# A change to a kernel

A Trainium2 kernel in Tile. Each change is traced through the code before it is run; then its result is given, and at the end why.

## The inputs

From the reference program:

~~~python
D_MODEL = 1024
BATCH = 1
SEQ = 1024
DEPTH = 2
NORM_EPS = 1e-6
GDN_HEADS = 4
GDN_HEAD_DIM = 128
GDN_WIDTH = GDN_HEADS * GDN_HEAD_DIM
GDN_CHUNK = 64
CONV_WIDTH = 4
GDN_COLS = 4 * GDN_WIDTH + 2 * GDN_HEADS
RWKV_HEADS = 8
RWKV_HEAD_DIM = 64
RWKV_WIDTH = RWKV_HEADS * RWKV_HEAD_DIM
DECAY_LORA = 64
AAA_LORA = 64
GATE_LORA = 128
RWKV_COLS = 3 * RWKV_WIDTH + DECAY_LORA + AAA_LORA + GATE_LORA
RWKV_GN_EPS = 64e-5
MIX_WIDTH = GDN_WIDTH + RWKV_WIDTH
LRU_WIDTH = D_MODEL
LRU_BLOCKS = 4
LRU_BLOCK = LRU_WIDTH // LRU_BLOCKS
LRU_C = 8.0
D_FF = -(-8 * D_MODEL // (3 * 256)) * 256
kernel_name = 'hybrid_gdn_rwkv7_rglru_block'
~~~

The reference program's inputs, by name, type and shape:

~~~text
x: float32 [1, 1024, 1024]
c: float32 [1, 1024]
norm_pre: float32 [2, 2, 1024]
norm_post: float32 [2, 2, 1024]
ada_w: float32 [2, 2, 1024, 3072]
ada_b: float32 [2, 2, 3072]
ffn_w_gate: float32 [2, 1024, 2816]
ffn_w_up: float32 [2, 1024, 2816]
ffn_w_down: float32 [2, 2816, 1024]
mix_w_in: float32 [1, 1024, 3848]
mix_w_out: float32 [1, 1024, 1024]
gdn_conv_w: float32 [1, 4, 1536]
gdn_a_log: float32 [1, 4]
gdn_dt_bias: float32 [1, 4]
gdn_norm_w: float32 [1, 128]
rwkv_mu: float32 [1, 1792]
rwkv_w0: float32 [1, 512]
rwkv_w2: float32 [1, 64, 512]
rwkv_a0: float32 [1, 512]
rwkv_a2: float32 [1, 64, 512]
rwkv_g2: float32 [1, 128, 512]
rwkv_k_k: float32 [1, 512]
rwkv_k_a: float32 [1, 512]
rwkv_r_k: float32 [1, 8, 64]
rwkv_ln_w: float32 [1, 512]
rwkv_ln_b: float32 [1, 512]
lru_w_in: float32 [1, 1024, 2048]
lru_conv_w: float32 [1, 4, 1024]
lru_conv_b: float32 [1, 1024]
lru_wa: float32 [1, 4, 256, 256]
lru_ba: float32 [1, 1024]
lru_wx: float32 [1, 4, 256, 256]
lru_bx: float32 [1, 1024]
lru_lambda: float32 [1, 1024]
lru_w_out: float32 [1, 1024, 1024]
~~~

## The kernel

This version passes the check below. Parts that the changes do not touch are left out, as marked.

~~~python
import math
from contextlib import ExitStack
from itertools import chain
import numpy as np
import concourse.bass as bass
import concourse.tile as tile
from concourse import mybir
from concourse._compat import with_exitstack
F32 = mybir.dt.float32
F32R = mybir.dt.float32r
F16 = mybir.dt.float16
BF16 = mybir.dt.bfloat16
AF = mybir.ActivationFunctionType
ALU = mybir.AluOpType
PSUM = bass.MemoryType.PSUM
DRAM = bass.MemoryType.DRAM
T, D, DFF = 1024, 1024, 2816
TH = 512
KD = D // 128
NF = DFF // 128
NORM_EPS = 1e-6
GN_EPS = 64e-5
EXPM05 = math.exp(-0.5)
MIX0 = 14
COUNTS = ((33, 24, 13), (25, 28, 25))
PARTS = ((0, 1), (1, 1), (2, 1))
PRE = 0
F_BANKS = ("mm", "mm", "es", "sb", "sa", "sa", "sa", "sb")
M_BANKS = ("mm", "mm", "es", "sa", "mm", "mm", "es", "sa")
G_TAGS = ("p",) * 6 + ("s1",) * 4 + ("cy",) * 6 + ("ar",) * 2 + ("s2",) * 2 + ("e",) * 2
NC32 = 832
G_LEVELS = 7
R_LEVELS = 6
NC16 = 128 + 64 + G_LEVELS * 128 + R_LEVELS * 64 + 512
def make_constants():
    p = np.arange(128)[:, None]
    f = np.arange(128)[None, :]
    f64 = np.arange(64)[None, :]
    q = p % 64
    ident = (p == f)
    ones = np.ones((128, 128))
    blk = (p // 64 == f // 64)
    incl = (p <= f)
    below = (p > f)
    bk = np.concatenate([q < f64, q <= f64], 1)
    i64 = (q == f64)
    reset = np.broadcast_to(np.arange(512)[None, :] % 64 != 0, (128, 512))
    parts = [ident, ones, blk, incl, below, bk, i64]
    lev = [ident, i64]
    for n in range(G_LEVELS):
        s = 1 << n
        lev.append((p // (2 * s) == f // (2 * s)) & ((p // s) % 2 == 1) & ((f // s) % 2 == 0))
    for n in range(R_LEVELS):
        s = 1 << n
        lev.append((q // (2 * s) == f64 // (2 * s)) & ((f64 // s) % 2 == 1) & ((q // s) % 2 == 0))
    return np.concatenate([np.asarray(a, np.float32) for a in parts + lev + [reset]], 1)
class Block:
    def __init__(self, ctx, tc, a, out, dbg=None):
        self.ctx, self.tc, self.nc, self.a, self.out = ctx, tc, tc.nc, a, out
        self.dbg = dbg or {}
        self.n = 0
        self.run()
    def nm(self, s):
        self.n += 1
        return f"{s}_{self.n}"
    def pool(self, name, space=None):
        if space is None:
            return self.ctx.enter_context(self.tc.tile_pool(name=name, bufs=1))
        return self.ctx.enter_context(self.tc.tile_pool(name=name, bufs=1, space=space))
    def t(self, tag, shape, dt=F32, bufs=None):
        return self.pools[tag][0].tile(list(shape), dt, name=self.nm(tag), tag=tag, bufs=bufs or self.pools[tag][1])
    def tags(self, pool, **bufs):
        for k, b in bufs.items():
            self.pools[k] = (pool, b)
    def mm(self, out, lhsT, rhs, start=True, stop=True):
        self.nc.tensor.matmul(out, lhsT=lhsT, rhs=rhs, start=start, stop=stop)
    def tr(self, out, in_, n=128):
        self.nc.tensor.transpose(out, in_, self.ident[:n, :n])
    def act(self, out, in_, func, bias=0.0, scale=1.0, accum_out=None):
        if accum_out is not None:
            return self.nc.scalar.activation(out, in_, func, bias=bias, scale=scale, accum_out=accum_out)
        return self.nc.scalar.activation(out, in_, func, bias=bias, scale=scale)
    def split(self, full, tag, eng=None):
        hi, lo = self.pair(tag)
        self.nc.vector.tensor_copy(hi, full)
        (eng or self.nc.vector).tensor_tensor(lo, full, hi, ALU.subtract)
        return hi, lo
    def rsqrt(self, ps, scale, eps_col, tag="e"):
        n = ps.shape[-1]
        s = self.t(tag, [128, n])
        self.act(s, ps, AF.Identity, bias=eps_col, scale=scale)
        y = self.t(tag, [128, n])
        self.act(y, s, AF.Abs_reciprocal_sqrt)
        q = self.t(tag, [128, n])
        self.act(q, y, AF.Square)
        self.nc.vector.scalar_tensor_tensor(s, s, -0.5, q, ALU.mult, ALU.mult)
        self.nc.vector.scalar_tensor_tensor(q, s, 1.5, y, ALU.add, ALU.mult)
        return q
    def load_w(self, w, c0, nk=KD, n=128, tag=None):
        nc = self.nc
        step = 512 // n
        out = []
        for k0 in range(0, nk, step):
            m = min(step, nk - k0)
            wf = self.t("wf", [128, step, n])[:, :m]
            nc.sync.dma_start(wf, w[k0 * 128:(k0 + m) * 128, c0:c0 + n].rearrange("(k p) c -> p k c", p=128))
            wh = self.t(tag or "wh", [128, step, n], F32R)[:, :m]
            wl = self.t(tag or "wl", [128, step, n], F32R)[:, :m]
            nc.scalar.copy(wh, wf)
            (nc.gpsimd if self.pool_lo else nc.vector).tensor_tensor(wl, wf, wh, ALU.subtract)
            out += [(wh[:, k], wl[:, k]) for k in range(m)]
        return out
    def now(self, steps):
        while True:
            try:
                next(steps)
            except StopIteration as e:
                return e.value
    def part(self, kind, steps):
        while True:
            try:
                next(steps)
            except StopIteration as e:
                return e.value
            yield kind
    def gemm_fm(self, ps, w, xs):
        self.now(self.gemm_steps(ps, w, xs))
    def gemm_steps(self, ps, w, xs):
        nk = len(xs)
        for k in range(nk):
            (wh, wl), (xh, xl) = w[k], xs[k]
            self.mm(ps, wh, xh, start=(k == 0), stop=False)
            self.mm(ps, wh, xl, start=False, stop=False)
            self.mm(ps, wl, xh, start=False, stop=(k == nk - 1))
            yield
    def run(self):
        nc, a = self.nc, self.a
        self.pools = {}
        self.bg = iter(())
        self.pool_lo = False
        self.c = self.pool("const")
        main = self.pool("main")
        self.tags(main, wf=2, wh=3, wl=3, ht=16, yx=9, sm1=6, ss=8, e=8, jk=1)
        psum = self.pool("psum", PSUM)
        self.tags(psum, mm=2, es=1, sa=3, sb=2)
        x1, x2, x3, mT = [self.dram(n) for n in ("x1", "x2", "x3", "mT")]
        with ExitStack() as self.ctx:
            self.tags(self.pool("start"), a0=6, k0=12, k1=1)
            self.setup_columns()
            xs = self.normed(a["x"][0], 0, True)
            hs, AB = self.first_h(xs)
            self.setup_constants()
            self.mixer_params(a["mix_w_in"][0])
        with ExitStack() as self.ctx:
            self.tags(self.pool("work"), p=12, ar=2, s1=8, h16=6, cy=12, s2=4, ch=6, sg=2, gp=4, st=2, gb=2, ad=3, egc=3,
                      **{f"S{i}": 1 for i in range(8)})
            hs, AB, late = self.mixer(a["x"][0], x1, mT, hs, AB)
            self.layers(hs, AB, x1, x2, x3, late)
    def pair(self, tag):
        if tag == "ar":
            u = self.t(tag, [128, 2, 512], F32R)
            return u[:, 0], u[:, 1]
        return self.t(tag, [128, 512], F32R), self.t(tag, [128, 512], F32R)
    def tick(self, n=1):
        for _ in range(n):
            next(self.bg, None)
    def drain(self):
        for _ in self.bg:
            pass
    def dram(self, name):
        return self.ctx.enter_context(self.tc.tile_pool(name="d" + name, bufs=1, space=DRAM)).tile([T, D], F32, name=name)
    def setup_constants(self):
        nc, a, c = self.nc, self.a, self.c
        k16 = c.tile([128, NC16], F16, name="k16")
        for j in range(0, NC16, 512):
            n = min(512, NC16 - j)
            st = self.t("k0", [128, 512])
            nc.sync.dma_start(st[:, :n], a["consts"][:, NC32 + j:NC32 + j + n])
            nc.vector.tensor_copy(k16[:, j:j + n], st[:, :n])
        self.id16 = k16[:, 0:128]
        self.i64h = k16[:, 128:192]
        self.glev = [k16[:, 192 + 128 * n:320 + 128 * n] for n in range(G_LEVELS)]
        o = 192 + 128 * G_LEVELS
        self.reset = k16[:, NC16 - 512:]
        self.rlev = [k16[:, o + 64 * n:o + 64 * n + 64] for n in range(R_LEVELS)]
    def setup_columns(self):
# ... lines 187 to 190 left out
        k32 = c.tile([128, 448], F32, name="k32")
        nc.sync.dma_start(k32[:, 0:128], a["consts"][:, 0:128])
        nc.sync.dma_start(k32[:, 128:448], a["consts"][:, 512:NC32])
        kr = c.tile([128, 384], F32R, name="kr")
# ... lines 195 to 202 left out
        sc = c.tile([128, 8], F32, name="sc")
        self.act(sc, pcc[:, 0:8], AF.Silu)
        self.sc = sc
        s1 = self.t("k0", [128, 128])
        nc.scalar.dma_start(s1[0:32], rows(a["norm_pre"], "l s (k p) -> (l s k) p", p=128))
        nc.scalar.dma_start(s1[32:128], rows(a["ada_b"], "l s (k p) -> (l s k) p", p=128))
        s2 = self.t("k0", [128, 128])
        spec = [("rwkv_mu", "o (k p) -> (o k) p", 14), ("rwkv_w0", "o (k p) -> (o k) p", 4),
                ("rwkv_a0", "o (k p) -> (o k) p", 4), ("rwkv_k_k", "o (k p) -> (o k) p", 4),
# ... lines 212 to 216 left out
        for name, pat, n in spec:
            src = a[name].rearrange("o (k h) d -> (o k) (h d)", h=2) if pat is None else rows(a[name], pat, p=128)
            nc.scalar.dma_start(s2[r:r + n], src)
            off[name] = r
            r += n
# ... lines 222 to 228 left out
        pc = self.t("mm", [128, 512])
        self.tr(pc[:, 0:128], s1)
        self.tr(pc[:, 128:128 + r], s2[:r], r)
        self.tr(pc[:, 256:256 + r3], s3[:r3], r3)
        cols = c.tile([128, 384], F32, name="cols")
# ... lines 234 to 240 left out
        dv = c.tile([128, 64], F32, name="dv")
# ... lines 242 to 256 left out
    def softplus_rest(self, y, n):
        nc, ts = self.nc, self.nc.vector.tensor_scalar
        d = self.t("sm1", [128, n])
        ts(d, y, 2.0, 0.0, ALU.add, ALU.add)
        nc.vector.reciprocal(d, d)
        z = self.t("sm1", [128, n])
        nc.vector.tensor_tensor(z, y, d, ALU.mult)
        z2 = self.t("sm1", [128, n])
        nc.vector.tensor_tensor(z2, z, z, ALU.mult)
        ts(d, z2, 2.0 / 17, 2.0 / 15, ALU.mult, ALU.add)
# ... lines 267 to 271 left out
    def softplus(self, x, n):
        nc = self.nc
        y = self.t("sm1", [128, n])
        self.act(y, x, AF.Abs)
        self.act(y, y, AF.Exp, scale=-1.0)
        l = self.softplus_rest(y, n)
        nc.vector.scalar_tensor_tensor(l, x, 0.0, l, ALU.max, ALU.add)
        return l
    def first_h(self, xs):
        nc = self.nc
        ab = self.c.tile([128, 32], F32, name="ab00")
        A, B = ab[:, 16:24], ab[:, 0:8]
        sums = {}
        def columns(cb):
# ... lines 286 to 288 left out
            for k0 in range(0, KD, 4):
                st = self.t("a0", [128, 4, 512])
                nc.sync.dma_start(st, self.a["ada_w"][0, 0][k0 * 128:(k0 + 4) * 128, cb * 512:(cb + 1) * 512].rearrange("(k p) c -> p k c", p=128))
                for k in range(k0, k0 + 4):
                    if k in (1, 3, 5):
                        self.mm(pr[0:1], self.sc[:, k:k + 1], st[:, k - k0], start=(k == 1), stop=(k == 5))
                    else:
                        self.ada_add(acc, st[:, k - k0], k)
            self.act(row[0:1], pr[0:1], AF.Copy)
            sums[cb] = acc, row
        def rest(cb):
            acc, row = sums.pop(cb)
            self.ada_sum(ab, acc, cb, 0, 0, row)
        part = lambda n: self.to_h(xs, A, B, range(4 * n, 4 * n + 4), ("mm", "sb"), True)
        for cb in (2, 0, 3):
            columns(cb)
# ... lines 305 to 310 left out
        return hs + part(1), (A, B)
    def ada_add(self, acc, st, k):
        nc = self.nc
        if k == 0:
            nc.vector.tensor_scalar(acc, st, self.sc[:, 0:1], 0.0, ALU.mult, ALU.add)
        else:
            nc.vector.scalar_tensor_tensor(acc, st, self.sc[:, k:k + 1], acc, ALU.mult, ALU.add)
    def ada_sum(self, ab, acc, cb, l, s, row=None):
        nc = self.nc
        nb = self.adab(l, s)
        ps = self.t("es", [128, 512])
        for m in range(4):
            self.mm(ps[:, m:m + 1], acc[:, m * 128:(m + 1) * 128], self.ones[:, 0:1], stop=row is None)
            if row is not None:
                self.mm(ps[:, m:m + 1], row[0:1, m * 128:(m + 1) * 128], self.ones[0:1, 0:1], start=False)
        nc.vector.tensor_tensor(ab[:, cb * 4:cb * 4 + 4], ps[:, 0:4], nb[:, cb * 4:cb * 4 + 4], ALU.add)
        if cb in (2, 3):
            o = 4 * cb - 8
            nc.vector.scalar_tensor_tensor(ab[:, 16 + o:20 + o], ab[:, 8 + o:12 + o], 1.0, self.pre(l, s)[:, o:o + 4], ALU.add, ALU.mult)
    def ada_steps(self, l, s, tag, blocks, res, gtag):
        nc, a = self.nc, self.a
        w = a["ada_w"][l, s]
        if 0 in blocks:
            ab = self.c.tile([128, 32], F32, name=f"ab{l}{s}")
        res["G"] = []
        for cb in blocks:
            acc = self.t(tag, [128, 512])
            for k in range(KD):
                st = self.t(tag, [128, 512])
                nc.sync.dma_start(st, w[k * 128:(k + 1) * 128, cb * 512:(cb + 1) * 512])
                self.ada_add(acc, st, k)
                yield
            if cb < 4:
                self.ada_sum(ab, acc, cb, l, s)
                if cb == 3:
                    res["A"], res["B"] = ab[:, 16:24], ab[:, 0:8]
            else:
                ps = self.t("es", [128, 512])
                o = (cb - 4) * 512
                br = self.t(tag, [128, 512])
                nc.sync.dma_start(br[0:1], a["ada_b"][l, s:s + 1, 2048 + o:2560 + o])
                nc.vector.tensor_tensor(acc[0:1], acc[0:1], br[0:1], ALU.add)
                self.mm(ps, self.ones, acc)
                wp = self.t(tag, [128, 512])
                nc.sync.dma_start(wp, a["norm_post"][l, s, o:o + 512].partition_broadcast(128))
                g = self.t(gtag, [128, 512])
                nc.vector.tensor_tensor(g, ps, wp, ALU.mult)
                res["G"].append(g)
            yield
    def load_x(self, x, t, tag="yx"):
        out = []
        for j in range(2):
            u = self.t(tag, [128, 512])
            self.nc.sync.dma_start(u, x[t * 128:(t + 1) * 128, j * 512:(j + 1) * 512])
            out.append(u)
        return out
    def rstd(self, ss):
        nc = self.nc
        r = self.t("sm1", [128, 1])
        nc.vector.tensor_tensor(r, ss[:, 0:1], ss[:, 1:2], ALU.add)
        nc.vector.tensor_scalar(r, r, 1.0 / D, NORM_EPS, ALU.mult, ALU.add)
        nc.gpsimd.tensor_tensor(r, r, self.mhalf[:, 0:1], ALU.pow)
        return r
    def square_sum(self, x, col):
        self.act(self.t("jk", [128, 512], BF16), x, AF.Square, accum_out=col)
    def normed(self, x, h, by_act=False):
        nc = self.nc
        xs = []
        for t in range(4):
            u = self.load_x(x, 4 * h + t)
            ss = self.t("sm1", [128, 2])
            for j in range(2):
                self.square_sum(u[j], ss[:, j:j + 1])
            r = self.rstd(ss)
            for j in range(2):
                if by_act:
                    self.act(u[j], u[j], AF.Copy, scale=r)
                else:
                    nc.vector.tensor_scalar(u[j], u[j], r, 0.0, ALU.mult, ALU.add)
            xs.append(u)
        return xs
    def to_h(self, xs, A, B, ks=range(KD), banks=("mm",), spread=False):
        nc = self.nc
        hs = []
        for k in ks:
            ps = self.t(banks[k % len(banks)], [128, 512])
            for t in range(4):
                self.tr(ps[:, t * 128:(t + 1) * 128], xs[t][k // 4][:, (k % 4) * 128:(k % 4) * 128 + 128])
            full = self.t("e", [128, 512])
            self.act(full, ps, AF.Identity, bias=B[:, k:k + 1], scale=A[:, k:k + 1])
            hs.append(self.split(full, "ht", nc.gpsimd if spread and k % 2 else None))
        return hs
    def prenorm(self, x, h, A, B):
        return self.to_h(self.normed(x, h), A, B)
    def down(self, lhs, w, h, x_in, x_out, Gb, banks, xtag="yx", last=False):
        nc = self.nc
        nk = w.shape[0] // 128
        ss = [self.t("ss", [128, 2]) for _ in range(4)]
        ys = [[None, None] for _ in range(4)]
        xs = None
        def prod(ps, g, w, t, k):
            (gh, gl), (wh, wl) = g, w
            sl = slice(t * 128, (t + 1) * 128)
            self.mm(ps, gh[:, sl], wh, start=(k == 0), stop=False)
            self.mm(ps, gh[:, sl], wl, start=False, stop=False)
            self.mm(ps, gl[:, sl], wh, start=False, stop=(k == nk - 1))
        def scaled(t, half):
            self.square_sum(ps[t], ss[t][:, half:half + 1])
            y = self.t("yx", [128, 512])
            nc.vector.tensor_tensor(y, ps[t], Gb[half], ALU.mult)
            ys[t][half] = y
        def finish(t):
            r = self.rstd(ss[t])
            xt = xs[t] if xs else self.load_x(x_in, 4 * h + t)
            for j in range(2):
                nc.vector.scalar_tensor_tensor(xt[j], ys[t][j], r, xt[j], ALU.mult, ALU.add)
                nc.sync.dma_start(x_out[(4 * h + t) * 128:(4 * h + t + 1) * 128, j * 512:(j + 1) * 512], xt[j])
        for half in range(2):
            ps = [self.t(banks[4 * half + t], [128, 512]) for t in range(4)]
            tail = []
            for k in range(nk):
                g = lhs(k)
                self.tick()
                in_tail = last and half == 1 and k >= nk - 7
                wp, = self.load_w(w[k * 128:(k + 1) * 128], half * 512, 1, 512, "ht" if in_tail else None)
                if in_tail:
                    tail.append((k, g, wp))
                else:
                    for t in range(4):
                        prod(ps[t], g, wp, t, k)
                if half == 1 and xtag != "yx" and k == min(nk - 1, 8):
                    xs = [self.load_x(x_in, 4 * h + t, xtag) for t in range(4)]
            for t in range(4):
                for k, g, wp in tail:
                    prod(ps[t], g, wp, t, k)
                scaled(t, half)
                if tail:
                    finish(t)
        if not last:
            for t in range(4):
                finish(t)
    def ffn(self, l, h, hs):
        nc, a = self.nc, self.a
        gs = []
        for f in range(NF):
            pg = self.t("mm", [128, 512])
            self.gemm_fm(pg, self.load_w(a["ffn_w_gate"][l], 128 * f), hs)
            pu = self.t("sa", [128, 512])
            self.gemm_fm(pu, self.load_w(a["ffn_w_up"][l], 128 * f), hs)
            g = self.t("e", [128, 512])
            self.act(g, pg, AF.Silu)
            nc.vector.tensor_tensor(g, pu, g, ALU.mult)
            gs.append(self.split(g, G_TAGS[f]))
            self.tick()
        return gs, a["ffn_w_down"][l]
    def lru(self, h, hs):
        nc, a = self.nc, self.a
        tt, stt, ts = nc.vector.tensor_tensor, nc.vector.scalar_tensor_tensor, nc.vector.tensor_scalar
        w = a["lru_w_in"][0]
        col = self.col
        E = lambda: self.t("e", [128, 512])
        if h == 0:
            n = self.t("sm1", [128, 8])
            ts(n, col["lru_lambda"], -1.0, 0.0, ALU.mult, ALU.add)
            sp = self.softplus(n, 8)
            self.cp = self.c.tile([128, 32], F32, name="cp")
# ... lines 477 to 480 left out
            self.carry = self.c.tile([128, 8], F32, name="carry")
        def branch(b):
            out = []
            for m in (2 * b, 2 * b + 1):
                ps = self.now(self.proj(w, 1024 + 128 * m, hs))
                cv = self.with_tail(ps, m, h)
                y = self.conv(ps, cv, lambda j: col["lru_conv_w"][:, 8 * j + m:8 * j + m + 1], col["lru_conv_b"][:, m:m + 1], "cy")
                out.append((y, self.split(y, "s1")))
            return out
        ys = []
        nxt = branch(0)
        for b in range(4):
# ... lines 493 to 497 left out
            for i, m in enumerate(ms):
                for out, wn, o2 in ((rs, "lru_wa", 16), (gs, "lru_wx", 24)):
                    ps = self.t("sa", [128, 512])
                    self.gemm_fm(ps, self.load_w(a[wn][0, b], 128 * i, 2), xp)
                    o = E()
                    self.act(o, ps, AF.Tanh, scale=0.5, bias=self.cp[:, o2 + m:o2 + m + 1])
                    out.append(o)
            zs = []
            for i, m in enumerate(ms):
                z = self.t("cy", [128, 512])
                ps = self.now(self.proj(w, 128 * m, hs))
                self.act(z, ps, AF.Square, scale=0.044715 ** 0.5)
                stt(z, z, 1.0, ps, ALU.add, ALU.mult)
                self.act(z, z, AF.Tanh, scale=(2 / math.pi) ** 0.5)
                stt(z, z, 1.0, ps, ALU.add, ALU.mult)
                zs.append(z)
            for i, m in enumerate(ms):
                stt(xb[i], gs[i], 1.0, xb[i], ALU.add, ALU.mult)
                self.act(gs[i], rs[i], AF.Exp, scale=self.cp[:, m:m + 1], bias=self.cp[:, m:m + 1])
                self.act(rs[i], rs[i], AF.Tanh, scale=self.cp[:, 8 + m:9 + m], bias=self.cp[:, 8 + m:9 + m])
            for r, g in zip(rs, gs):
                stt(r, g, 1.0, r, ALU.add, ALU.mult)
                stt(g, r, 2.0, r, ALU.add, ALU.mult)
                self.act(g, g, AF.Sqrt, scale=-1.0)
            for i, m in enumerate(ms):
                r, g = rs[i], gs[i]
                stt(xb[i], xb[i], 0.5, g, ALU.mult, ALU.mult)
                ts(r, r, 1.0, 0.0, ALU.add, ALU.add)
                nc.vector.tensor_tensor_scan(g, r, xb[i], 0.0 if h == 0 else self.carry[:, m:m + 1], ALU.mult, ALU.add)
                if h == 0:
                    nc.vector.tensor_copy(self.carry[:, m:m + 1], g[:, 511:512])
                stt(g, g, 0.5, zs[i], ALU.mult, ALU.mult)
                ys.append(self.split(g, "p" if m < 6 else "ar"))
        return ys, a["lru_w_out"][0]
    def layers(self, hs, AB, x1, x2, x3, late):
        out = self.out[0]
        subs = [(lambda h, hs: self.ffn(0, h, hs), x1, x2), (self.lru, x2, x3), (lambda h, hs: self.ffn(1, h, hs), x3, out)]
        ids = [(0, 1), (1, 0), (1, 1)]
        res = [dict() for _ in subs]
        for n, (body, x_in, x_out) in enumerate(subs):
            if n == 0:
                self.bg = chain(self.ada_steps(0, 1, "ad", (4, 5), res[0], "st"), self.ada_steps(1, 0, "ad", range(6), res[1], "gb"))
            else:
                self.bg = self.ada_steps(*ids[n + 1], "ad", range(6), res[n + 1], "st") if n + 1 < len(subs) else iter(())
            for h in range(2):
                self.pool_lo = n == 1
                gs, wd = body(h, hs)
                self.pool_lo = False
                if h == 0:
                    late()
                    hs = self.prenorm(x_in, 1, *AB)
                elif n + 1 < len(subs):
                    self.drain()
                    AB = res[n + 1]["A"], res[n + 1]["B"]
                    hs = self.prenorm(x_out, 0, *AB)
                self.down(lambda k: gs[k], wd, h, x_in, x_out, res[n]["G"], F_BANKS if n or h else F_BANKS[4:] + F_BANKS[:4],
                          "p", n + 1 == len(subs) and h == 1)
                late = lambda: None
    def mixer(self, x, x_out, mT, hs, AB):
        nc, a, c = self.nc, self.a, self.c
        w = a["mix_w_in"][0]
        self.tails = c.tile([128, 26, 3], F32, name="tails")
        r0, r1 = {}, {}
        self.bg = chain(self.ada_steps(0, 0, "ad", (4, 5), r0, "gb"), self.ada_steps(0, 1, "ad", range(4), r1, None))
        self.S = {}
        self.pool_lo = True
        groups = [(h, i) for h in range(2) for i in (0, 4, 1, 5, 2, 6, 3, 7)]
        half = {}
        state = {}
        def unit(n):
            h, i = groups[n]
            if i == 0:
                self.hs = self.prenorm(x, h, *AB) if h else hs
                half["sc"] = self.gdn_scalars(self.hs)
                yield 0
            if i < 4:
                steps = self.gdn(w, self.hs, half["sc"], i, h)
            else:
                if i == 4:
                    half["lora"] = yield from self.part(0, self.rwkv_lora(w, self.hs, h))
                steps = self.rwkv(w, self.hs, *half["lora"], i - 4, h)
            first = yield from self.part(0, steps)
            second = yield from self.part(1, first())
            o = yield from self.part(2, second())
            nc.sync.dma_start(mT[i * 128:(i + 1) * 128, h * 512:(h + 1) * 512], o)
        units = [unit(n) for n in range(len(groups))]
        at = [(float(n), 0, 0) for n in range(len(groups))]
        left = set(range(len(groups)))
        mixed = False
        while left:
            n = min((n for n in left if at[n][1] or not any(m in left and not at[m][1] for m in range(n))), key=lambda n: (at[n][0], n))
            tau, kind, count = at[n]
            if not mixed and tau >= MIX0:
                mixed = True
                self.drain()
                self.mix_out(0, x, x_out, mT, r0["G"], M_BANKS)
                out_AB = r1["A"], r1["B"]
                out_hs = None
            if mixed and out_hs is None and tau >= len(groups) + PRE and all(at[m][1] for m in left):
                out_hs = self.prenorm(x_out, 0, *out_AB)
            try:
                k = next(units[n])
            except StopIteration:
                left.remove(n)
                continue
            count = count + 1 if k == kind else 0
            gdn = groups[n][1] < 4
            begin, span = PARTS[k]
            at[n] = (n + begin + span * count / COUNTS[not gdn][k], k, count)
        hs, AB = out_hs, out_AB
        self.pool_lo = False
        return hs, AB, lambda: self.mix_out(1, x, x_out, mT, r0["G"], F_BANKS)
    def mix_out(self, h, x, x_out, mT, Gb, banks):
        nc = self.nc
        def lhs(k):
            u = self.t("e", [128, 512])
            nc.sync.dma_start(u, mT[k * 128:(k + 1) * 128, h * 512:(h + 1) * 512])
            return self.split(u, "p" if h == 0 else "ht")
        self.down(lhs, self.a["mix_w_out"][0], h, x, x_out, Gb, banks)
    def mixer_params(self, w):
        nc, a, c = self.nc, self.a, self.c
        g2 = c.tile([128, 512], F32, name="g2")
        nc.sync.dma_start(g2, a["rwkv_g2"][0])
        w2a2 = c.tile([128, 512], F32, name="w2a2")
        nc.sync.dma_start(w2a2[0:64], a["rwkv_w2"][0])
        nc.sync.dma_start(w2a2[64:128], a["rwkv_a2"][0])
        wab = c.tile([128, KD, 8], F32, name="wab")
        nc.sync.dma_start(wab, w[:, 2048:2056].rearrange("(k p) c -> p k c", p=128))
        wabr = c.tile([128, 2, KD, 8], F32R, name="wabr")
        nc.vector.tensor_copy(wabr[:, 0], wab)
        nc.vector.tensor_tensor(wabr[:, 1], wab, wabr[:, 0], ALU.subtract)
        hd = c.tile([128, 16], F32, name="hd")
        nc.sync.dma_start(hd[:, 0:4], a["gdn_a_log"][0].partition_broadcast(128))
        nc.sync.dma_start(hd[:, 4:8], a["gdn_dt_bias"][0].partition_broadcast(128))
        self.act(hd[:, 8:12], hd[:, 0:4], AF.Exp)
        self.g2, self.w2a2, self.wabr, self.hd = g2, w2a2, wabr, hd
    def with_tail(self, ps, idx, h):
        nc = self.nc
        cv = self.t("e", [128, 515])
        if h == 0:
            nc.vector.memset(cv[:, 0:3], 0.0)
        else:
            nc.vector.tensor_copy(cv[:, 0:3], self.tails[:, idx, :])
        self.act(cv[:, 3:515], ps, AF.Copy)
        if h == 0:
            nc.vector.tensor_copy(self.tails[:, idx, :], cv[:, 512:515])
        return cv
    def proj(self, w, c0, hs):
        ps = self.t("mm", [128, 512])
        yield from self.gemm_steps(ps, self.load_w(w, c0), hs)
        self.tick()
        return ps
    def conv(self, ps, cv, wcol, bias=0.0, tag="e"):
        nc = self.nc
        y = self.t(tag, [128, 512])
        self.act(y, ps, AF.Identity, scale=wcol(3), bias=bias)
        for j in range(3):
            nc.vector.scalar_tensor_tensor(y, cv[:, j:j + 512], wcol(j), y, ALU.mult, ALU.add)
        return y
    def head_sum(self, x, mat, scale=1.0, tag="e", bank="es", more=None):
        q = self.t(tag, [128, 512])
        self.act(q, x, AF.Square, scale=scale)
        if more is not None:
            self.nc.gpsimd.tensor_tensor(q, q, more, ALU.add)
        ps = self.t(bank, [128, 512])
        self.mm(ps, mat, q)
        return ps
    def gdn_scalars(self, hs):
        nc = self.nc
        ps = self.t("mm", [128, 512])
        wh, wl = self.wabr[:, 0], self.wabr[:, 1]
        for k in range(KD):
            self.mm(ps[0:8], wh[:, k], hs[k][0], start=(k == 0), stop=False)
            self.mm(ps[0:8], wh[:, k], hs[k][1], start=False, stop=False)
            self.mm(ps[0:8], wl[:, k], hs[k][0], start=False, stop=(k == KD - 1))
        ab = self.t("e", [128, 512])
        nc.vector.tensor_copy(ab[0:8], ps[0:8])
        pt = self.t("es", [128, 512])
        for t in range(4):
            self.tr(pt[:, t * 8:t * 8 + 8], ab[0:8, t * 128:(t + 1) * 128], 8)
        o = self.t("sg", [128, 8, 16])
        x = o[:, 0, :]
        v = lambda r: r.rearrange("p (t h) -> p t h", h=4)
# ... lines 681 to 693 left out
        nc.vector.tensor_scalar(o[:, 6, :], o[:, 1, :], 0.5, 0.0, ALU.mult, ALU.add)
        self.gp = [self.t("gp", [128, 16], F32R) for _ in range(2)]
        nc.vector.tensor_copy(self.gp[0], x)
        nc.vector.tensor_tensor(self.gp[1], x, self.gp[0], ALU.subtract)
        return o
    def gdn(self, w, hs, sc, i, h):
        q = yield from self.gdn_inputs(w, hs, i, h)
        gp = self.gp
        def first():
            c = yield from self.gdn_first(q, sc, gp, i)
            return lambda: self.gdn_second(q, sc, c, i, h)
        return first
    def gdn_inputs(self, w, hs, i, h):
        nc = self.nc
        out = []
        for n in range(3):
# ... lines 710 to 716 left out
            if n != 1:
                nc.vector.scalar_tensor_tensor(o, th, 1.0, y, ALU.add, ALU.mult)
            else:
                nc.vector.scalar_tensor_tensor(y, th, 1.0, y, ALU.add, ALU.mult)
                ss = self.head_sum(y, self.ones)
                r = self.rsqrt(ss, 1.0, self.eps[4 * NORM_EPS])
                nc.vector.tensor_tensor(o, y, r, ALU.mult)
            out.append(o)
        ps = (yield from self.proj(w, 1536 + 128 * i, hs))
        th = self.t("e", [128, 512])
# ... lines 727 to 730 left out
        nc.vector.scalar_tensor_tensor(o, th, 1.0, z, ALU.add, ALU.mult)
        out.append(o)
        return out
    def inverse(self, im, lev, nlev, first, one16, one32, prod, shape, tags):
        nc = self.nc
        pv = lambda ps: ps.rearrange("p (c n) -> p c n", n=shape[2])
        X = Z = None
        for n in range(nlev):
            lv = self.t("h16", shape, F16)
            nc.gpsimd.tensor_tensor(lv, first, lev[n].unsqueeze(1).to_broadcast(shape), ALU.mult)
            last = n == nlev - 1
            pw = self.t("sa", [128, 512])
            if n == 0:
                prod(pw, lv, None)
                yield
                X = self.t("h16", shape, F16)
                nc.vector.tensor_tensor(X, one16, pv(pw), ALU.subtract)
                Z = self.t("h16", shape, F16)
# ... lines 749 to 752 left out
            Y = self.t("h16", shape, F16)
# ... lines 754 to 759 left out
            X = self.t(tags[0] if last else "h16", shape, F32 if last else F16)
            Z = self.t(tags[1] if last else "h16", shape, F32 if last else F16)
# ... lines 762 to 766 left out
        R = self.t("s1", shape)
        nc.vector.tensor_tensor(R, one32, pv(pr), ALU.subtract)
        return X, Z, R
    def gdn_first(self, q, sc, gp, i):
# ... lines 771 to 778 left out
        bank = lambda: self.t("sa", [128, 512])
        gm = self.t("s1", S4)
        for t in range(4):
            nc.vector.tensor_scalar(gm[:, t], self.below, s(0, t), 0.0, ALU.mult, ALU.add)
        pe = bank()
        self.mm(pe, self.incl, fl(gm))
        yield
        e = self.t("s1", S4)
        self.act(e, pv(pe), AF.Exp)
        nc.vector.tensor_tensor(e, e, bc(self.below), ALU.mult)
# ... lines 789 to 792 left out
        for t in range(4):
            nc.vector.scalar_tensor_tensor(e[:, t], tl(pp, t), s(1, t), e[:, t], ALU.mult, ALU.mult)
        im = self.t("s1", S4)
        nc.gpsimd.tensor_tensor(im, e, bc(self.ident), ALU.add)
        def prod(ps, x, y):
            for t in range(4):
                self.mm(tl(ps, t), x[:, t], self.id16 if y is None else y[:, t])
        Z, X, R = yield from self.inverse(im, self.glev, G_LEVELS, e, bc(self.id16), bc(self.ident), prod, S4, ("cy", "s1"))
        pz = bank()
# ... lines 802 to 807 left out
        yield
        et = self.t("cy", S4)
        self.act(et, pv(pet), AF.Exp)
        nc.vector.tensor_tensor(et, et, bc(self.incl), ALU.mult)
        pb = bank()
        for t in range(4):
            for j in range(2):
                self.mm(tl(pb, t), gp[j][:, 4 * t + i:4 * t + i + 1].to_broadcast([128, 128]), self.inclr, start=(j == 0), stop=(j == 1))
        yield
        qe = self.t("cy", S4)
        self.act(qe, pv(pb), AF.Exp)
        nc.vector.tensor_tensor(qe, qe, pv(qT), ALU.mult)
# ... lines 820 to 827 left out
        yield
        kd = self.t("cy", S4)
        for t in range(4):
            self.act(kd[:, t], tl(pk, t), AF.Copy, scale=s(3, t))
# ... lines 832 to 834 left out
        yield
        bv = self.t("cy", S4)
        for t in range(4):
            self.act(bv[:, t], tl(pvv, t), AF.Copy, scale=s(6, t))
        return Z, et, qe, kd, bv
    def gdn_second(self, q, sc, carry, i, h):
# ... lines 841 to 844 left out
        s = lambda row, t: sc[:, row, 4 * t + i:4 * t + i + 1]
        o = self.t("s2", [128, 512])
        if h == 0:
            S = self.t(f"S{i}", [128, 128])
            nc.vector.memset(S, 0.0)
            self.S[i] = S
        for t in range(4):
            S = self.S[i]
            pc = self.t("sb", [128, 512])
            self.mm(pc[:, 0:128], tl(kT, t), S)
            yield
            rhs = self.t("ch", [128, 128])
            nc.vector.scalar_tensor_tensor(rhs, pc[:, 0:128], s(5, t), bv[:, t], ALU.mult, ALU.add)
            self.mm(pc[:, 128:256], Z[:, t], rhs)
            yield
            vn = self.t("ch", [128, 128])
            nc.vector.tensor_copy(vn, pc[:, 128:256])
            self.mm(pc[:, 256:384], kd[:, t], vn)
            self.mm(pc[:, 384:512], S, qe[:, t], stop=False)
            self.mm(pc[:, 384:512], vn, et[:, t], start=False)
            nc.vector.scalar_tensor_tensor(S, S, s(4, t), pc[:, 256:384], ALU.mult, ALU.add)
            self.act(tl(o, t), pc[:, 384:512], AF.Copy)
            yield
        qq = self.t("s2", [128, 512])
        self.act(qq, qT, AF.Square, scale=128 * NORM_EPS ** 0.5)
        ss = self.head_sum(o, self.ones, 1.0, "s2", "sb", qq)
        r = self.rsqrt(ss, 1.0 / 128, self.eps[512 * NORM_EPS ** 2], "s2")
        nc.vector.tensor_tensor(o, o, r, ALU.mult)
        nc.vector.tensor_tensor(o, o, zT, ALU.mult)
        return o
    def shifted(self, ps, idx, j, h, tag):
        nc = self.nc
        cv = self.with_tail(ps, idx, h)
        y = self.t(tag, [128, 512])
        self.act(y, ps, AF.Identity, scale=self.omu[:, j:j + 1])
        nc.vector.scalar_tensor_tensor(y, cv[:, 2:514], self.col["rwkv_mu"][:, j:j + 1], y, ALU.mult, ALU.add)
        return y
    def rwkv_lora(self, w, hs, h):
        nc = self.nc
        wdad = self.shifted((yield from self.proj(w, 2056 + 1536, hs)), 24, 12, h, "st")
        self.act(wdad[0:64], wdad[0:64], AF.Tanh)
        sgd = self.shifted((yield from self.proj(w, 2056 + 1664, hs)), 25, 13, h, "st")
        self.act(sgd, sgd, AF.Tanh, scale=0.5)
        nc.vector.tensor_scalar(sgd, sgd, 0.5, 0.5, ALU.mult, ALU.add)
        return sgd, wdad
    def rwkv_inputs(self, w, hs, sgd, wdad, p, h):
# ... lines 891 to 895 left out
        E = lambda: self.t("e", [128, 512])
# ... lines 897 to 905 left out
        G = E()
# ... lines 907 to 910 left out
        self.act(G, G, AF.Exp, scale=-1.0)
        egc = self.t("egc", [128, 8])
        nc.vector.tensor_copy(egc, eg[:, :, 64])
        k = self.shifted((yield from self.proj(w, 2056 + 512 + 128 * p, hs)), 12 + 4 + p, 4 + p, h, "e")
        ss = self.head_sum(k, self.blk, cl(self.col["rwkv_k_k"]))
        rn = self.rsqrt(ss, 1.0, self.eps[NORM_EPS])
        stt(rn, k, cl(self.col["rwkv_k_k"]), rn, ALU.mult, ALU.mult)
        ar = self.t("ar", [128, 8, 2, 64])
        tt(ar[:, :, 0, :], c8(rn), eg[:, :, 0:64], ALU.mult)
        kf = E()
        ts(kf, ta, cl(self.hka), cl(self.oka), ALU.mult, ALU.add)
# ... lines 922 to 928 left out
        r = self.shifted((yield from self.proj(w, 2056 + 128 * p, hs)), 12 + p, p, h, "e")
        tt(ar[:, :, 1, :], c8(r), eg[:, :, 1:65], ALU.mult)
        stt(r, r, cl(self.col["rwkv_r_k"]), k, ALU.mult, ALU.mult)
        pb = self.t("es", [128, 512])
# ... lines 933 to 935 left out
        tt(bo, pb, v, ALU.mult)
        return ar, bt, kt, v, bo, egc
    def rwkv(self, w, hs, sgd, wdad, p, h):
        q = yield from self.rwkv_inputs(w, hs, sgd, wdad, p, h)
        def first():
            c = yield from self.rwkv_first(q)
            return lambda: self.rwkv_second(q, c, sgd, p, h)
        return first
    def rwkv_first(self, q):
        nc = self.nc
        ar, bt, kt, v, bo, egc = q
        S8 = [128, 8, 64]
        c8 = lambda x: x.rearrange("p (c n) -> p c n", n=64)
# ... lines 949 to 951 left out
        def each(ps, f, g, n=64):
            for c in range(8):
                for j in hh:
                    self.mm(ps[j, c * n:c * n + n], f(j, c), g(j, c))
        def masked(x, tags):
            lo, hi = self.t(tags[0], S8), self.t(tags[1], S8)
            for c0 in (0, 4):
                ps = bank()
                for c in range(4):
                    for j in hh:
                        self.mm(ps[j, c * 128:c * 128 + 128], x[j, (c0 + c) * 64:(c0 + c) * 64 + 64], ar[j, c0 + c])
                yield
                pv = ps.rearrange("p (c n) -> p c n", n=128)
# ... lines 965 to 968 left out
        def turned(x, tag):
            ps = bank()
            each(ps, lambda j, c: x[j, c * 64:c * 64 + 64], lambda j, c: self.ident[j, j])
            yield
            y = self.t(tag, S8)
            nc.scalar.copy(y, c8(ps))
            return y
        ab, abq = yield from masked(bt, ("s1", "cy"))
        im = self.t("s1", S8)
        nc.gpsimd.tensor_tensor(im, ab, bc(self.i64), ALU.add)
        def prod(ps, x, y):
            each(ps, lambda j, c: x[j, c], (lambda j, c: self.i64h[j]) if y is None else (lambda j, c: y[j, c]))
        X, Z, R = yield from self.inverse(im, self.rlev, R_LEVELS, ab, bc(self.i64h), bc(self.i64), prod, S8, ("s1", "cy"))
        pz = bank()
        prod(pz, R, Z)
        yield
        nc.vector.tensor_tensor(Z, Z, c8(pz), ALU.add)
        vtk = yield from turned(v, "s1")
        ktk = yield from turned(kt, "s1")
        ak, akq = yield from masked(kt, ("s1", "s1"))
        pu = bank()
        each(pu, lambda j, c: ak[j, c], lambda j, c: vtk[j, c])
        yield
        u = self.t("cy", S8)
        nc.scalar.copy(u, c8(pu))
        py = bank()
        each(py, lambda j, c: vtk[j, c], lambda j, c: akq[j, c])
        yield
        yv = self.t("cy", S8)
        nc.scalar.copy(yv, c8(py))
        pk = bank()
        each(pk, lambda j, c: ktk[j, c], lambda j, c: vtk[j, c])
        yield
        kv = self.t("cy", S8)
        nc.vector.tensor_tensor(kv, c8(pk), egc.unsqueeze(2).to_broadcast(S8), ALU.mult)
        btk = yield from turned(bt, "cy")
        return Z, abq, btk, u, yv, kv
    def rwkv_second(self, q, carry, sgd, p, h):
        nc = self.nc
        ar, bt, kt, v, bo, egc = q
        Z, abq, btk, u, yv, kv = carry
        stt = nc.vector.scalar_tensor_tensor
        hh = [slice(0, 64), slice(64, 128)]
        yT = self.t("s2", [128, 512])
        key = 4 + p
        if h == 0:
            S = self.t(f"S{key}", [128, 64])
            nc.vector.memset(S, 0.0)
            self.S[key] = S
        for c in range(8):
            S = self.S[key]
            cs = slice(c * 64, c * 64 + 64)
            pc = self.t("sb", [128, 512])
            for j in hh:
                self.mm(pc[j, 0:64], ar[j, c, 0], S[j])
            yield
            se = self.t("ch", [128, 64])
            stt(se, S, egc[:, c:c + 1], kv[:, c], ALU.mult, ALU.add)
            rhs = self.t("ch", [128, 64])
            nc.vector.tensor_tensor(rhs, pc[:, 0:64], u[:, c], ALU.add)
            for j in hh:
                self.mm(pc[j, 64:128], Z[j, c], rhs[j])
            yield
            sa = self.t("ch", [128, 64])
            nc.vector.tensor_scalar(sa, pc[:, 64:128], -1.0, 0.0, ALU.mult, ALU.add)
            for j in hh:
# ... lines 1035 to 1046 left out
        ss = self.head_sum(yT, self.blk, 1.0, "s2", "sb")
# ... lines 1048 to 1056 left out
INS = ["x", "c", "norm_pre", "norm_post", "ada_w", "ada_b", "ffn_w_gate", "ffn_w_up", "ffn_w_down",
# ... lines 1058 to 1062 left out
def block_kernel(ctx, tc, ins, out, dbg=None):
    Block(ctx, tc, ins, out, dbg)
_INS = INS
_OUTS = [((1, T, D), "float32")]
def kernel(**inputs):
# ... lines 1068 to 1071 left out
    for name in INS + ["consts"]:
        arr = np.ascontiguousarray(make_constants() if name == "consts" else inputs[name])
        arrays[f"in_{name}_dram"] = arr
        aps[name] = nc.dram_tensor(f"in_{name}_dram", arr.shape, mybir.dt.from_np(arr.dtype), kind="ExternalInput").ap()
    out = nc.dram_tensor("out_0_dram", (1, T, D), F32, kind="ExternalOutput").ap()
# ... lines 1077 to 1081 left out
~~~

## The check

Each version is built for the chip and then run in the instruction-level simulator with its race detector on. The run must end, and the outputs must be finite and agree with the reference within bounds. A version can fail by a data race, a semaphore race, a deadlock, NaN or inf, wrong values, a read of memory that it has not written, or a refusal by the build. The simulator fills memory that was never written with NaN and refuses most reads of bytes that still belong to an earlier tile. Tile gives a tile its slot at its first write; tiles of one tag take their slots in the order in which the code first writes them, while other ready work may be reordered; a deadlock over slots is found when the kernel is built. The race detector takes semaphore waits and drains, with what follows from them, as order. Queue order serves between TensorE's matmuls and transposes, except in the row-tile case below; on another engine it does not order a compute instruction's write after an earlier compute instruction's read, whatever the distance. It also counts as data races, when nothing orders them, two engines on one PSUM bank and 32-partition quadrant, reads included; two matmuls from different row tiles of one tiling mode into one bank and quadrant; and two Pool instructions in which different Q7 cores both read or both write the same 16 partitions, the cores being counted from each operand's start partition. A wait on an engine's compute instruction covers its earlier compute instructions. Most reads of SBUF or PSUM bytes last written under another tensor's name are refused, padding included.

## Change 1, to the kernel above

~~~diff
--- before.py
+++ after.py
@@ -23,11 +23,11 @@
 EXPM05 = math.exp(-0.5)
 MIX0 = 14
 COUNTS = ((33, 24, 13), (25, 28, 25))
-PARTS = ((0, 1), (1, 1), (2, 1))
+PARTS = ((0, 1), (1, 1.2), (2.2, 1.3))
 PRE = 0
 F_BANKS = ("mm", "mm", "es", "sb", "sa", "sa", "sa", "sb")
 M_BANKS = ("mm", "mm", "es", "sa", "mm", "mm", "es", "sa")
-G_TAGS = ("p",) * 6 + ("s1",) * 4 + ("cy",) * 6 + ("ar",) * 2 + ("s2",) * 2 + ("e",) * 2
+G_TAGS = ("p",) * 5 + ("s1",) * 4 + ("cy",) * 6 + ("ar",) * 2 + ("s2",) * 3 + ("e",) * 2
 NC32 = 832
 G_LEVELS = 7
 R_LEVELS = 6
@@ -140,7 +140,7 @@
         self.pool_lo = False
         self.c = self.pool("const")
         main = self.pool("main")
-        self.tags(main, wf=2, wh=3, wl=3, ht=16, yx=9, sm1=6, ss=8, e=8, jk=1)
+        self.tags(main, p=20, wf=2, wh=3, wl=3, ht=16, sm1=6, ss=8, e=8, jk=1)
         psum = self.pool("psum", PSUM)
         self.tags(psum, mm=2, es=1, sa=3, sb=2)
         x1, x2, x3, mT = [self.dram(n) for n in ("x1", "x2", "x3", "mT")]
@@ -152,7 +152,7 @@
             self.setup_constants()
             self.mixer_params(a["mix_w_in"][0])
         with ExitStack() as self.ctx:
-            self.tags(self.pool("work"), p=12, ar=2, s1=8, h16=6, cy=12, s2=4, ch=6, sg=2, gp=4, st=2, gb=2, ad=3, egc=3,
+            self.tags(self.pool("work"), ar=2, s1=8, h16=6, cy=12, s2=6, ch=5, sg=2, gp=4, st=2, gb=2, ad=3, egc=3,
                       **{f"S{i}": 1 for i in range(8)})
             hs, AB, late = self.mixer(a["x"][0], x1, mT, hs, AB)
             self.layers(hs, AB, x1, x2, x3, late)
@@ -357,10 +357,10 @@
                 nc.vector.tensor_tensor(g, ps, wp, ALU.mult)
                 res["G"].append(g)
             yield
-    def load_x(self, x, t, tag="yx"):
+    def load_x(self, x, t):
         out = []
         for j in range(2):
-            u = self.t(tag, [128, 512])
+            u = self.t("p", [128, 512])
             self.nc.sync.dma_start(u, x[t * 128:(t + 1) * 128, j * 512:(j + 1) * 512])
             out.append(u)
         return out
@@ -402,7 +402,7 @@
         return hs
     def prenorm(self, x, h, A, B):
         return self.to_h(self.normed(x, h), A, B)
-    def down(self, lhs, w, h, x_in, x_out, Gb, banks, xtag="yx", last=False):
+    def down(self, lhs, w, h, x_in, x_out, Gb, banks, ahead=False, last=False):
         nc = self.nc
         nk = w.shape[0] // 128
         ss = [self.t("ss", [128, 2]) for _ in range(4)]
@@ -416,7 +416,7 @@
             self.mm(ps, gl[:, sl], wh, start=False, stop=(k == nk - 1))
         def scaled(t, half):
             self.square_sum(ps[t], ss[t][:, half:half + 1])
-            y = self.t("yx", [128, 512])
+            y = self.t("p", [128, 512])
             nc.vector.tensor_tensor(y, ps[t], Gb[half], ALU.mult)
             ys[t][half] = y
         def finish(t):
@@ -438,8 +438,8 @@
                 else:
                     for t in range(4):
                         prod(ps[t], g, wp, t, k)
-                if half == 1 and xtag != "yx" and k == min(nk - 1, 8):
-                    xs = [self.load_x(x_in, 4 * h + t, xtag) for t in range(4)]
+                if half == 1 and ahead and k == min(nk - 1, 8):
+                    xs = [self.load_x(x_in, 4 * h + t) for t in range(4)]
             for t in range(4):
                 for k, g, wp in tail:
                     prod(ps[t], g, wp, t, k)
@@ -527,7 +527,7 @@
                 if h == 0:
                     nc.vector.tensor_copy(self.carry[:, m:m + 1], g[:, 511:512])
                 stt(g, g, 0.5, zs[i], ALU.mult, ALU.mult)
-                ys.append(self.split(g, "p" if m < 6 else "ar"))
+                ys.append(self.split(g, "p" if m < 5 else "s2" if m < 6 else "ar"))
         return ys, a["lru_w_out"][0]
     def layers(self, hs, AB, x1, x2, x3, late):
         out = self.out[0]
@@ -551,7 +551,7 @@
                     AB = res[n + 1]["A"], res[n + 1]["B"]
                     hs = self.prenorm(x_out, 0, *AB)
                 self.down(lambda k: gs[k], wd, h, x_in, x_out, res[n]["G"], F_BANKS if n or h else F_BANKS[4:] + F_BANKS[:4],
-                          "p", n + 1 == len(subs) and h == 1)
+                          True, n + 1 == len(subs) and h == 1)
                 late = lambda: None
     def mixer(self, x, x_out, mT, hs, AB):
         nc, a, c = self.nc, self.a, self.c
~~~

### Trace

1. The diff, hunk by hunk.
 - `PARTS` lengthens part 1 to span 1.2, and moves part 2 to begin 2.2 with span 1.3.
 - `G_TAGS` becomes p×5, s1×4, cy×6, ar×2, s2×3, e×2.
 - `main` gains `p=20` and loses `yx=9`; the work pool loses `p=12`, `s2` goes 4→6, and `ch` goes 6→5.
 - `load_x` and `scaled` write "p".
 - `down` takes `ahead` in place of `xtag`; `lru` puts m=5 in "s2"; `layers` passes `True`.

2. Names. `self.pools["p"]` is set on `main` before `load_x` first runs in `normed(a["x"][0], 0, True)`. The work pool's `tags` call no longer names p, so it overrides nothing. No printed line still uses "yx" or `xtag`. `mix_out` omits `ahead`, so `xs` stays None and `finish` loads for itself, as "yx" did before. The layers' calls passed "p" before and pass True now, with the same meaning.

3. G_TAGS length: 5+4+6+2+3+2 = 22 = NF. Slots needed: p 10 of 20, s1 8 of 8, cy 12 of 12, s2 6 of 6, e 4 of 8. The "ar" pair is one [128,2,512] tile, so ar needs 2 of 2. All fit.

4. Space in the work phase, in bytes per partition.
 - Const, printed tiles: k16 3968, k32 1792, kr 1536, sc 32, cols 1536, dv 256, four ab 512, g2 and w2a2 4096, wab 256, wabr 512, hd 64, tails 320, cp 128, carry 32. Sum 15040.
 - Main: p 40960, wf 4096, wh and wl 12288, ht 32768, sm1 about 384, ss 256, e 8×2080 = 16640, jk 1024. Sum 108416.
 - Work: ar 8192, s1 16384, h16 6144, cy 24576, s2 12288, ch 2560, sg 1024, gp 256, st 4096, gb 4096, ad 6144, egc 96, S 3072. Sum 88928.
 - Total 212384. The Trainium skill's SBUF page leaves 224−16 = 208 KiB, which is 212992. The change adds −2048+4096−512 = 1536 bytes, and a few hundred remain. Const tiles in left-out lines could eat that; the printed lines fit.
 - Start phase: 15040+108416 plus a0 49152 and k0 24576 is about 197 KB, with k1 unseen. This fits.

5. Can p run out in the layers? In n=0, h=0, `gs` holds 10 p when `late()` runs `mix_out(1)`. Its lhs pairs use "ht". After half 1, `ys` holds 8 and `finish(0)` loads 2: 10+8+2 = 20, exactly the pool. `finish(1)` reuses what `finish(0)` frees. `prenorm` then takes 8: 18. In `down` with ahead, half 0 leaves 4 ys. At half 1, k=8, the p pairs (k 0..4) have had their last reads, so 8 xs + 4 ys + 4 more = 16. For lru, k = min(7,8) = 7, after p pairs 0..4 and the s2 pair 5 were read. The last sublayer's tail is k≥15: ar, s2 and e, no p. Enough everywhere.

6. Can p run out in the mixer? Which tags the inputs use is partly left out; four p tiles per unit is the old size's reading (12 = 3 units).
 - Unit 8 starts at tau 8.0 with 8 tiles in `normed`. Unit 4's `gdn_second` has 12 yields, so it ends near 4+2.2+1.3·11/13 = 7.3 and is gone. Units 5, 6, 7 hold at most 12: 20 at worst.
 - `mix_out(0)` at tau 14: units 11, 12, 13 live, ys 8 + xt 2 = 10. At four each that would be 22. Yet unit 11 is an rwkv unit (i=5) in part 2, and the printed `rwkv_second` unpacks bt, kt, v without a visible use, while bt, kt and v are read in `rwkv_first`. If those are dead, unit 11 holds one: 1+4+4+10 = 19.
 - Were it over, unit 11's remaining work uses ch, sb and s2 in its printed lines, not p, and ready work may run ahead, so its tiles still come free. No cycle is visible.

7. Do overlapping first parts exhaust "sa" (3)? Part 1 now runs n+1 to n+2.2, so two units overlap for 0.2, the last sixth of one and the first sixth of the next. The printed late steps (pb, pk, turned) hold one bank at a yield; the early steps hold one, or perhaps two inside the partly hidden `inverse`. At most 3. At MIX0, unit 12 and unit 13's first step hold one each and M_BANKS takes the third. Unit 14 has not begun, so both mm banks are free.

8. cy (12). rwkv carries Z, abq, btk, u, yv, kv = 6; gdn carries Z, et, qe, kd, bv = 5. With rwkv n still in part 2 until about n+3.4, gdn n+1 complete at n+3.2, and rwkv n+2 begun at n+3 with abq: 6+5+1 = 12. The next cy of unit n+2 is the last inverse level's Z, about a dozen yields in, 1+1.2·12/28 = 1.51, so n+3.51, after unit n ends. Exactly enough. The s1 tiles: at most two or three late plus gm, e, im early, within 8.

9. Overlapping second parts: n+2.2 to n+3.5, two units for 0.3. ch: gdn holds none across a yield in the printed lines, rwkv holds se. The worst pair holds 1 while the other writes up to 3, so 4 ≤ 5. s2: one end needs o, qq, q, then s, y, q with qq and the earlier q freed by reads; about 4–5 with the other's o, under 6. sb: one pc each, and the ender's pc is dead when its `head_sum` takes a bank. `rwkv_second`'s end is left out, but it previously fitted s2=4, so with one more held it needs 5.

10. ar (2): unit n until n+3.5, n+2 from about n+2.4, n+4 not before n+4. This holds. egc likewise. st: the second half's `sgd` is written near tau 9.6 while unit 7 may still need the old one until about 10.4. That stalls one e and one mm slot; unit 7's printed remaining tiles are ch, sb and s2, shared only with unit 8, which needs no new `sgd`. So it frees itself.

11. Data order. `mix_out(0)` reads mT columns of units 0..7; unit 7 finishes by 10.5, before MIX0 14. The tails and S states of h=1 follow h=0 by 8 units. Reused slots get their waits from Tile, so slot turnover leaves no unordered access. F32R pairs and F32 tiles in p and s2 are equal in bytes, and each is written under its own name before it is read. Arithmetic is unchanged, so values stand.

12. Weighing. Nothing alters values or drops a wait. The tight places are a few hundred bytes of SBUF, 12 cy slots and 20 p slots, each closing at or just under its limit on printed lines. The riskiest new access is `finish`'s `load_x` into "p" during `late()`, closed by `p=20` against 10+8+2. The forecast is a pass; if it fails, a slot deadlock or lack of space found at build would come first.

Verdict before the run: it passes the check (chance of passing: 77 in 100).

### Result

The version passed the check.

## Why change 1 passed

A near version deadlocked:

~~~text
DeadlockException: Deadlock detected!
Tile p_3242_15065 (needed by I-15066, InstDMACopy from kernel.py::364) is waiting for a slot of tag 'p' of pool 'main' (bufs=20); all of that tag's slots are held by p_2711_12792, p_2712_12793, p_2730_12877, p_2731_12878, p_2748_12961, p_2749_12962, p_2766_13045, p_2767_13046, p_2784_13129, p_2785_13130, p_2802_13213, p_2803_13214, p_3165_14807, p_3167_14811, p_3169_14815, p_3171_14819, p_3234_15047, p_3236_15051, p_3238_15055, p_3240_15059.
[cut]
~~~

From that version to this one:

~~~diff
--- before.py
+++ after.py
@@ -28,5 +28,5 @@
 F_BANKS = ("mm", "mm", "es", "sb", "sa", "sa", "sa", "sb")
 M_BANKS = ("mm", "mm", "es", "sa", "mm", "mm", "es", "sa")
-G_TAGS = ("p",) * 6 + ("s1",) * 4 + ("cy",) * 6 + ("ar",) * 2 + ("s2",) * 2 + ("e",) * 2
+G_TAGS = ("p",) * 5 + ("s1",) * 4 + ("cy",) * 6 + ("ar",) * 2 + ("s2",) * 3 + ("e",) * 2
 NC32 = 832
 G_LEVELS = 7
@@ -358,8 +358,8 @@
                 res["G"].append(g)
             yield
-    def load_x(self, x, t, tag="p"):
+    def load_x(self, x, t):
         out = []
         for j in range(2):
-            u = self.t(tag, [128, 512])
+            u = self.t("p", [128, 512])
             self.nc.sync.dma_start(u, x[t * 128:(t + 1) * 128, j * 512:(j + 1) * 512])
             out.append(u)
@@ -403,5 +403,5 @@
     def prenorm(self, x, h, A, B):
         return self.to_h(self.normed(x, h), A, B)
-    def down(self, lhs, w, h, x_in, x_out, Gb, banks, xtag="p", last=False):
+    def down(self, lhs, w, h, x_in, x_out, Gb, banks, ahead=False, last=False):
         nc = self.nc
         nk = w.shape[0] // 128
@@ -439,6 +439,6 @@
                     for t in range(4):
                         prod(ps[t], g, wp, t, k)
-                if half == 1 and xtag != "p" and k == min(nk - 1, 8):
-                    xs = [self.load_x(x_in, 4 * h + t, xtag) for t in range(4)]
+                if half == 1 and ahead and k == min(nk - 1, 8):
+                    xs = [self.load_x(x_in, 4 * h + t) for t in range(4)]
             for t in range(4):
                 for k, g, wp in tail:
@@ -528,5 +528,5 @@
                     nc.vector.tensor_copy(self.carry[:, m:m + 1], g[:, 511:512])
                 stt(g, g, 0.5, zs[i], ALU.mult, ALU.mult)
-                ys.append(self.split(g, "p" if m < 6 else "ar"))
+                ys.append(self.split(g, "p" if m < 5 else "s2" if m < 6 else "ar"))
         return ys, a["lru_w_out"][0]
     def layers(self, hs, AB, x1, x2, x3, late):
@@ -552,5 +552,5 @@
                     hs = self.prenorm(x_out, 0, *AB)
                 self.down(lambda k: gs[k], wd, h, x_in, x_out, res[n]["G"], F_BANKS if n or h else F_BANKS[4:] + F_BANKS[:4],
-                          "p", n + 1 == len(subs) and h == 1)
+                          True, n + 1 == len(subs) and h == 1)
                 late = lambda: None
     def mixer(self, x, x_out, mT, hs, AB):
~~~

The easiest place to break is `late()` in `layers`. There `mix_out(1)` runs while `gs` of `ffn(0, 0, ...)` is still unread. `scaled` fills eight `p` tiles and `finish` loads two more through `load_x`. `G_TAGS` with `("p",) * 5` keeps five pairs, so 10 + 8 + 2 = 20 meets `p=20`.

The near version has `("p",) * 6`, hence 12 held tiles. The message fits: six consecutive pairs from `p_2711` to `p_2803`, then four `ys` tiles (`p_3165` to `p_3171`) and four more (`p_3234` to `p_3240`), 20 in all. The waiting `InstDMACopy` is likely the first `load_x` of `finish(0)`. Only `finish` would free a `ys` slot, and only the `down` after `late()` would free a pair.

The rule is from the message: a tile waits while all slots of its tag are held. At the other `finish` calls in `layers`, `down` has already read the `p` pairs of its own `gs`, so the edit of `lru` and the switch to `ahead` are not needed to explain this deadlock (not run apart). Before the change `yx=9` was separate from `p=12`, which protected the same six pairs.

On a chip. No chip run of this version is shown, and a pass in the simulator leaves that open.

The trace in hindsight. The forecast was right. Step 5 decided it: 10+8+2 = 20, the very place where the near version stops with 12+8. The byte sum of step 4 recounts to 212384, leaving a few hundred, and step 3's tag counts hold. Step 6 leaves out that `mix_out(0)` writes its `lhs` pairs in "p"; the products have read all of them before `finish`, so its 10 there stands. Steps 6 to 10 rested partly on left-out lines (`rwkv_second`, `inverse`, the inputs), and step 4 on unseen const tiles; the pass settles that SBUF space and the slots of p, cy, s2, ch, sa and st suffice at build.

To carry over. When two tags are merged into one pool, add up at each helper call the tiles the caller still holds unread and those the helper needs before it frees any, as with `gs` across `late()`.
